# A change to a kernel

A Trainium2 kernel in Tile. Each change is traced through the code before it is run; then its result is given, and at the end why.

## The inputs

From the reference program:

~~~python
D_MODEL = 1024
BATCH = 1
SEQ = 256
DEPTH = 2
MLA_HEADS = 6
MLA_Q_RANK = 384
MLA_KV_RANK = 256
MLA_NOPE = 64
MLA_ROPE = 32
MLA_QK = MLA_NOPE + MLA_ROPE
MLA_V = 64
DIFF_HEADS = 4
DIFF_QK = 64
DIFF_V = 2 * DIFF_QK
GQA_HEADS = 6
GQA_KV_HEADS = 2
GQA_GROUP = GQA_HEADS // GQA_KV_HEADS
GQA_DIM = 64
GRID_W = 64
Q_BLOCK = 128
ROPE_THETA = 10000.0
EPS = 1e-6
FFN_HIDDEN = -(-(8 * D_MODEL) // (3 * 256)) * 256
IN_SIZES = [
    MLA_Q_RANK, MLA_KV_RANK, MLA_ROPE,
    DIFF_HEADS * 2 * DIFF_QK, DIFF_HEADS * 2 * DIFF_QK, DIFF_HEADS * DIFF_V,
    GQA_HEADS * GQA_DIM, GQA_KV_HEADS * GQA_DIM, GQA_KV_HEADS * GQA_DIM,
]
IN_WIDTH = sum(IN_SIZES)
IN_OFFSETS = [int(v) for v in np.cumsum(IN_SIZES)[:-1]]
MIX_WIDTH = MLA_HEADS * MLA_V + DIFF_HEADS * DIFF_V + GQA_HEADS * GQA_DIM
HEAD_DIM = 64
NA_HEADS = 8
NA_WIDTH = NA_HEADS * HEAD_DIM
NA_KH_MAX = 8
NA_KW = 16
NA_QCOLS = 16
NA_KCOLS = NA_QCOLS + NA_KW
SW_HEADS = 8
SW_KV_HEADS = 2
SW_WINDOW = 128
def setup_inputs(seed=0):
    out = dict(first_inputs(seed))
    for name, value in second_inputs(seed + 1).items():
        if name != "x":
            out[name + "_2"] = value
    return out
def setup_inputs(seed=0):
    import zlib
    import numpy as np
    out = dict(_drawn_inputs(seed))
    spreads = {}
    factors = {'mla_q_norm': 8.0,
     'mla_kv_norm': 8.0,
     'mla_q_gain': 8.0,
     'mla_k_gain': 8.0,
     'diff_q_gain': 4.109,
     'diff_k_gain': 3.832,
     'diff_out_gain': 4.325,
     'gqa_q_gain': 8.0,
     'gqa_k_gain': 8.0,
     'ffn_norm': 3.022,
     'emb_ln_g_2': 7.748,
     'emb_ln_b_2': 7.743,
     'b_gate_2': 34.288,
     'na_rpb_2': 8.0,
     'sw_sink_2': 64.0}
    for name, (base, spread) in spreads.items():
        noise = np.random.default_rng([zlib.crc32(name.encode()), seed]).standard_normal(out[name].shape)
        drawn = base * np.exp(spread * noise) if base else spread * noise
        out[name] = __import__('jax').numpy.asarray(drawn.astype(out[name].dtype))
    for name, factor in factors.items():
        out[name] = (out[name] * factor).astype(out[name].dtype)
    return out
~~~

## The kernel

This version passes the check below. Parts that the changes do not touch are left out, as marked.

~~~python
import math
from contextlib import ExitStack
import numpy as np
import concourse.bacc as bacc
import concourse.bass as bass
import concourse.tile as tile
from concourse import mybir
from concourse.bass_utils import run_bass_kernel_spmd
F32 = mybir.dt.float32
F32R = mybir.dt.float32r
I32 = mybir.dt.int32
AF = mybir.ActivationFunctionType
OP = mybir.AluOpType
AX = mybir.AxisListType.X
PSUM = bass.MemoryType.PSUM
D = 1024
L = 2
FF = 2816
FFE = 3584
NE = 8
EPS = 1e-6
LN_EPS = 1e-5
ALPHA = (2 * L) ** 0.25
NEG = -1e30
SLOTS = 128
# ... lines 26 to 47 left out
TABS = _o
CST_W = dict(ident=128, ltri=128, ones=128, iota=128, tie=64)
CST_O = {}
# ... lines 51 to 56 left out
UAHEAD = 9
W1 = (1.0, 0.75, 0.8, 1.0)
W2 = (1.12, 1.12)
class Feed:
    def __init__(self, nc, wsp, rings):
        self.nc, self.wsp, self.rings = nc, wsp, rings
        self.units, self.pieces = [], []
        self.raws, self.tiles = {}, {}
        self.nu = self.np = 0
    def plan(self, W, nk, c0, n, cap=1024, ring="r1", off=0):
# ... lines 67 to 70 left out
        for u in range(0, nk, kk):
            kn = min(kk, nk - u)
            self.units.append((W[u * 128:(u + kn) * 128, c0:c0 + n], kn, n, ring))
            for s in range(0, kn, sk):
                m = min(sk, kn - s)
                self.pieces.append((len(self.units) - 1, s, m, n))
                out.append((len(self.pieces) - 1, off + u + s, m))
        return out
    def load(self, upto):
        while self.nu < min(upto, len(self.units)):
            ap, kn, n, ring = self.units[self.nu]
            if ring not in self.rings:
                return
            raw = self.rings[ring].tile([128, kn, n], F32, name="raw", tag="raw")
            self.nc.sync.dma_start(raw, ap.rearrange("(k p) n -> p k n", p=128))
            self.raws[self.nu] = raw
            self.nu += 1
    def split(self, upto):
        while self.np < min(upto, len(self.pieces)):
            u, s, m, n = self.pieces[self.np]
            self.load(u + UAHEAD)
            if u not in self.raws:
                return
            raw = self.raws[u]
            hi = self.wsp.tile([128, m, n], F32R, name="whi", tag="whi")
            lo = self.wsp.tile([128, m, n], F32R, name="wlo", tag="wlo")
            self.nc.scalar.activation(hi, raw[:, s:s + m], AF.Copy)
            self.nc.vector.tensor_sub(lo, raw[:, s:s + m], hi.bitcast(F32))
# ... lines 99 to 103 left out
def drain(g):
    for _ in g:
        pass
class Fill:
    def __init__(self, gen):
        self.gen, self.spent, self.due, self.done, self.held = gen, 0.0, 0.0, set(), False
    def step(self):
# ... lines 111 to 115 left out
        if isinstance(c, str):
            self.done.add(c)
# ... lines 118 to 124 left out
        self.held = False
        self.due = max(self.due, self.spent)
    def drive(self, main, each):
        for _ in main:
# ... lines 129 to 131 left out
def build(tc, T, out, stop=None):
    with ExitStack() as ctx:
        _build(ctx, tc, T, out, stop)
def _build(ctx, tc, T, out, stop):
    nc = tc.nc
    V, S, P, G = nc.vector, nc.scalar, nc.tensor, nc.gpsimd
    cst = ctx.enter_context(tc.tile_pool(name="cst", bufs=1))
    ring = ctx.enter_context(tc.tile_pool(name="ring", bufs=5))
    wsp = ctx.enter_context(tc.tile_pool(name="wsp", bufs=5))
    sm = ctx.enter_context(tc.tile_pool(name="sm", bufs=4))
    rings = {"r1": ring}
    feed = Feed(nc, wsp, rings)
    X = cst.tile([128, 2, D], F32, name="X")
    xs = T["x"].rearrange("(t p) d -> p t d", p=128)
    nc.sync.dma_start(X[:, 0], xs[:, 0])
    cc = cst.tile([128, CSTS], F32, name="cc")
    S.dma_start(cc, T["cst"])
    nc.sync.dma_start(X[:, 1], xs[:, 1])
    C = {k: cc[:, CST_O[k]:CST_O[k] + w] for k, w in CST_W.items()}
    ident = C["ident"]
    cols = cst.tile([128, L, COLS], F32, name="cols")
    G.dma_start(cols, T["cols"])
    def col(l, k, i=0):
        o = COL_O[k] + i
        return cols[:, l, o:o + 1]
    def brow(dst, name, off, n):
        src = T[name]
        G.dma_start(dst, bass.AP(tensor=src.tensor, offset=src.offset + off, ap=[[0, 128], [1, n]]))
    rows = {}
    def row(l, k):
        return rows[l][:, ROW_O[k]:ROW_O[k] + ROW_W[k]]
    mhalf = cst.tile([128, 32], F32, name="mhalf")
    V.memset(mhalf, -0.5)
    def rsq(src, mul, add, name):
        shp = list(src.shape)
        n = int(np.prod(shp[1:]))
        t = sm.tile(shp, F32, name=name + "v", tag="rsqv")
        V.tensor_scalar(t, src, mul, add, op0=OP.mult, op1=OP.add)
        r = sm.tile(shp, F32, name=name, tag="rsqr")
        mh = mhalf[:, :n]
        if len(shp) == 3:
            mh = mh.rearrange("p (a b) -> p a b", a=shp[1])
        G.tensor_tensor(r, t, mh, op=OP.pow)
        return r
    def bc(ap, n):
        return ap[:, :, None].to_broadcast(list(ap.shape) + [n])
    def bc4(r, n):
        return r[:, :, :, None].to_broadcast(list(r.shape) + [n])
    def split_t(ps, hi, lo, g=None):
        if g is not None:
            S.activation(hi, ps, AF.Copy, scale=g)
            V.scalar_tensor_tensor(lo, ps, g, hi.bitcast(F32), op0=OP.mult, op1=OP.subtract)
        else:
# ... lines 185 to 196 stand in the diff
            return (act.tile([128, m, 256], F32R, name="th", tag="th", bufs=3),
                    act.tile([128, m, 256], F32R, name="tl", tag="tl", bufs=3))
        def xb_t(src, m, th, tl, t, g=None):
            ps = pp.tile([128, m, 128], F32, name="tps", tag="pp")
            for k in range(m):
                P.transpose(ps[:, k], src[:, k * 128:k * 128 + 128], ident)
            ts = slice(t * 128, t * 128 + 128)
            split_t(ps, th[:, :, ts], tl[:, :, ts], g)
        def xb(src, m, g=None):
            th, tl = tpair(m)
            for t in range(2):
                xb_t(src[:, t], m, th, tl, t, g)
            return th, tl
        def xgain(src, m, gain):
            th, tl = tpair(m)
            for k in range(m):
                ps = pp.tile([128, 256], F32, name="tps", tag="pp")
                for t in range(2):
                    P.transpose(ps[:, t * 128:t * 128 + 128], src[:, t, k * 128:k * 128 + 128], ident)
                split_t(ps, th[:, k], tl[:, k], gain(k))
            return th, tl
        def mm3(ps, xt, k, t, hi, lo, first, last):
            xh, xl = xt
            ts = slice(t * 128, t * 128 + 128)
            P.matmul(ps, xh[:, k, ts], hi, start=first, stop=False)
            P.matmul(ps, xh[:, k, ts], lo, start=False, stop=False)
            P.matmul(ps, xl[:, k, ts], hi, start=False, stop=last)
        def lin(xt, plan, n, evac, mid=None, at=8):
            nk = plan[-1][1] + plan[-1][2]
            cost = 6 * n / 2400
            ps = [pp.tile([128, n], F32, name="mmp", tag="pp") for _ in range(2)]
            if mid is None:
                for i, k0, m in plan:
                    hi, lo = feed.get(i)
                    for j in range(m):
                        k = k0 + j
                        for t in range(2):
                            mm3(ps[t], xt[k // 4], k % 4, t, hi[:, j], lo[:, j], k == 0, k == nk - 1)
# ... lines 235 to 238 left out
            for t in range(2):
                for i, k0, m in plan:
                    hi, lo = feed.get(i, plan[0][0] + 5)
                    for j in range(m):
# ... lines 243 to 245 left out
                        mm3(ps[t], xt()[k // 4], k % 4, t, hi[:, j], lo[:, j], k == 0, k == nk - 1)
# ... lines 247 to 250 left out
        def lin_t(xbs, plans, evac, mid=None, at=4, after=None, before=None):
            ps = [[pp.tile([128, 512], F32, name="mmp", tag="pp") for _ in range(2)] for _ in range(2)]
            nb = len(plans)
            def mm(i, xt, t, k, hi, lo, m):
                for j in range(2):
                    js = slice(j * 512, j * 512 + 512)
                    mm3(ps[j][t], xt, k, t, hi[:, 0, js], lo[:, 0, js], i == 0 and k == 0, i == nb - 1 and k == m - 1)
            nxt = xbs[0]()
            for i, plan in enumerate(plans):
                cur = nxt
                m = len(plan)
                if i < nb - 1 and not (i == 0 and mid):
                    for q, (p, k, _) in enumerate(plan):
                        hi, lo = feed.get(p)
# ... lines 265 to 270 left out
                for t in range(2):
                    for q, (p, k, _) in enumerate(plan):
                        hi, lo = feed.get(p, plan[0][0] + 5)
# ... lines 274 to 289 left out
        def headsq(src, nh, d, name):
            o = sm.tile([128, 2, nh], F32, name=name, tag="hssq")
            m = nh if nh * d <= 512 else nh // 2
            for h in range(0, nh, m):
                j = hd.tile([128, 2, m, d], F32, name="hsq", tag="big")
                S.activation(j, src[:, :, h:h + m], AF.Square)
                V.tensor_reduce(o[:, :, h:h + m], j, axis=AX, op=OP.add)
            return o
        class Norm:
            def __init__(self, i, gname=None, goff=0):
                self.i = i
                self.g = tok([128, D], "ng")
                self.r, self.xg, self.st = [None, None], [None, None], [None, None]
                if i is None:
                    brow(self.g, gname, goff, D)
                else:
                    self.b = tok([128, D], "nb_")
                    brow(self.g, "lnrows", i * 2 * D, D)
                    brow(self.b, "lnrows", (i * 2 + 1) * D, D)
            def part(self, t, j):
                js = slice(j * 512, j * 512 + 512)
                if self.i is None:
                    if j == 0:
                        self.xg[t] = tok([128, D], "xg")
                        self.st[t] = sm.tile([128, 2], F32, name="xss", tag="xss")
                    V.tensor_mul(self.xg[t][:, js], X[:, t, js], self.g[:, js])
                    junk = hd.tile([128, 512], F32, name="junk", tag="big")
                    S.activation(junk, X[:, t, js], AF.Square, accum_out=self.st[t][:, j:j + 1])
                else:
                    if j == 0:
                        self.st[t] = sm.tile([128, 2, 6], F32, name="st", bufs=2)
                    V.bn_stats(self.st[t][:, j], X[:, t, js])
            def norm(self, t):
                if self.i is None:
                    o = sm.tile([128, 1], F32, name="xs1", tag="xs1")
                    V.tensor_add(o, self.st[t][:, 0:1], self.st[t][:, 1:2])
                    self.r[t] = rsq(o, 1.0 / D, EPS, "rx")
                    return
                mv = sm.tile([128, 2], F32, name="mv", bufs=2)
                V.bn_aggr(mv, self.st[t])
                r = rsq(mv[:, 1:2], 1.0, LN_EPS, "lnr")
                for j in range(2):
                    js = slice(j * 512, j * 512 + 512)
                    V.scalar_tensor_tensor(X[:, t, js], X[:, t, js], mv[:, 0:1], self.g[:, js],
                                           op0=OP.subtract, op1=OP.mult)
                for j in range(2):
                    js = slice(j * 512, j * 512 + 512)
                    V.scalar_tensor_tensor(X[:, t, js], X[:, t, js], r, self.b[:, js], op0=OP.mult, op1=OP.add)
            def xpose(self, t):
                if t == 0:
                    self.xt = [tpair(4), tpair(4)]
                src = X[:, t] if self.i is not None else self.xg[t]
                for b in range(2):
                    xb_t(src[:, b * 512:b * 512 + 512], 4, *self.xt[b], t)
            def resid(self, j, t, ps):
                js = slice(j * 512, j * 512 + 512)
                V.tensor_add(X[:, t, js], ps, X[:, t, js])
                self.part(t, j)
            def resid2(self, j, t, ps):
                js = slice(j * 512, j * 512 + 512)
                V.scalar_tensor_tensor(X[:, t, js], X[:, t, js], ALPHA, ps, op0=OP.mult, op1=OP.add)
                self.part(t, j)
        def qkT(q, k=None, kcol=None):
            ps = pp.tile([128, 2, 256], F32, name="qtp", tag="pp")
            srcs = [q] if k is None else [q, k]
            n, w = len(srcs), q(0).shape[-1]
# ... lines 356 to 366 left out
        def scores(q, qi, k, ki, rows_):
            sp = pp.tile([128, 2, 256], F32, name="sps", tag="pp")
            for t in range(2):
                ts = slice(t * 128, t * 128 + 128)
# ... lines 371 to 374 left out
        def softmax_e(sp, sc):
            mx = sm.tile([128, 2], F32, name="mx")
# ... lines 377 to 380 left out
            den = sm.tile([128, 2], F32, name="den")
# ... lines 382 to 387 left out
        def softmax_b(sp, bias, sink=None):
            e = hd.tile([128, 2, 258], F32, name="E2", tag="E", bufs=4)
            mx = sm.tile([128, 2], F32, name="mx")
# ... lines 391 to 398 left out
            den = sm.tile([128, 2], F32, name="den")
# ... lines 400 to 456 left out
        def rope(dst, src, tbl, nh, ng, f, pair=False):
# ... lines 458 to 515 left out
        PM = plan_moe(feed, T)
        def ffn(N, plan, M, evac, rstd):
            h = [tok([128, 2, n], "h") for _, n in FC]
            up, down = plan
            def hb(k0, m):
                th, tl = tpair(m)
                for t in range(2):
# ... lines 523 to 526 left out
                    ts = slice(t * 128, t * 128 + 128)
# ... lines 528 to 530 left out
            for ci, (c0, n) in enumerate(FC):
# ... lines 532 to 539 left out
                if ci == 0:
                    drain(lin(lambda: N.xt, up[ci][0], n, evg, lambda: N.xpose(1), 4 if rstd else 8))
                else:
                    drain(lin(N.xt, up[ci][0], n, evg))
                if ci == len(FC) - 1:
                    x0 = xbs[0]()
                drain(lin(N.xt, up[ci][1], n, evu))
            drain(lin_t([lambda: x0] + xbs[1:], down, evac, after=M.norm, before=lambda: M.xpose(0)))
# ... lines 548 to 550 left out
        def layer1(l, N):
# ... lines 552 to 562 left out
            def small():
                lv = row(l, "lam").rearrange("p (a b d) -> p a b d", a=2, b=2)
                lp = sm.tile([128, 2, 64], F32, name="lp", bufs=1)
                V.tensor_mul(lp, lv[:, :, 0], lv[:, :, 1])
                ls = sm.tile([128, 2], F32, name="ls", bufs=1)
                V.tensor_reduce(ls, lp, axis=AX, op=OP.add)
                le = sm.tile([128, 2], F32, name="le", bufs=1)
                S.activation(le, ls, AF.Exp)
                V.tensor_sub(nlam, le[:, 1:2], le[:, 0:1])
                V.tensor_scalar(nlam, nlam, 1.0, -linit, op0=OP.mult, op1=OP.add)
                V.tensor_mul(mcol, col(l, "gq"), col(l, "gk"))
                V.tensor_scalar(dcol, col(l, "dout"), 1.0 - linit, None, op0=OP.mult)
# ... lines 575 to 581 left out
            drain(lin(lambda: N.xt, p["gq"], 384, ev(gq), lambda: N.xpose(1), 4 if l else 8))
            drain(lin(N.xt, p["gkv"], 256, ev(gkv)))
# ... lines 584 to 594 left out
            drain(lin(N.xt, p["cq"], 384, ev(cq)))
# ... lines 596 to 620 left out
            st = {}
# ... lines 622 to 691 left out
            def msm(h):
                return lambda o: softmax_e(scores(o, 0, o, 1, slice(0, 96)), st["sq"][h // 3][:, :, h % 3])
# ... lines 694 to 697 left out
            oss = sm.tile([128, 2, 4], F32, name="oss", bufs=1)
            def dqk(h):
                hs = slice(h * 128, h * 128 + 128)
                return lambda: qkT(lambda t: st["dq"][:, t, hs], lambda t: st["dk"][:, t, hs])
            def dsm(h):
                def f(o):
                    es = [softmax_e(scores(o, 0, o, 1, slice(m * 64, m * 64 + 64)),
                                    st["sdq"][:, :, h * 2 + m]) for m in range(2)]
                    (e0, r0), (e1, r1) = es
                    c1_ = sm.tile([128, 2], F32, name="c1_")
                    V.tensor_scalar(c1_, r1, nlam, None, op0=OP.mult)
                    for t in range(2):
                        V.tensor_scalar(e0[:, t], e0[:, t], r0[:, t:t + 1], None, op0=OP.mult)
                        V.scalar_tensor_tensor(e0[:, t], e1[:, t], c1_[:, t:t + 1], e0[:, t], op0=OP.mult, op1=OP.add)
                    return e0, None
                return f
            def dfin(h):
                mh = mixb[:, :, h * 128:h * 128 + 128]
                def f(o, _):
                    j = hd.tile([128, 2, 128], F32, name="oj", tag="PT")
                    for t in range(2):
                        S.activation(j[:, t], o[:, t], AF.Square, accum_out=oss[:, t, h:h + 1])
                    S.activation(mh, o, AF.Copy)
                    ro = rsq(oss[:, :, h], 1.0 / 128, EPS, "ro")
                    V.tensor_mul(mh, mh, bc(ro, 128))
                return f
            heads = [Head(dqk(h), dsm(h), lambda k, h=h: st["dv"][:, k, h * 128:h * 128 + 128], 128, dfin(h))
# ... lines 725 to 729 left out
            M = st["M"] = Norm(None, "ffn", l * D)
            drain(st["wo"])
            return M
        def mixer(l, N):
            p = P2[l]
            def evs(dst, sc=1.0):
                def f(t, ps):
                    S.activation(dst[:, t], ps, AF.Copy, scale=sc)
                return f
            sq = tok([128, 2, 4, 2, 64], "sqp")
            def evq(t, ps):
                S.activation(sq[:, t].rearrange("p i v d -> p v i d"), ps.rearrange("p (v i d) -> p v i d", v=2, i=4),
                             AF.Copy, scale=0.125)
            skv = tk2([128, 2, 256], "skv")
            nq, nk = tok([128, 2, 512], "nq"), tok([128, 2, 512], "nk")
            drain(lin(lambda: N.xt, p["sq"], 512, evq, lambda: N.xpose(1)))
            drain(lin(N.xt, p["skv"], 256, evs(skv)))
            swm = tk2([128, 2, 256], "swm")
            G.dma_start(swm, T["swm"])
            skr = act.tile([128, 2, 2, 64], F32, name="skr", tag="gkr")
            V.tensor_copy(skr, skv[:, :, :128].rearrange("p t (h d) -> p t h d", h=2))
            for src, nh in ((sq.rearrange("p t i v d -> p t (i v) d"), 8), (skr, 2)):
                a = src[:, :, :, :16]
                t1 = hd.tile([128, 2, nh, 16], F32, name="pr1", tag="big")
                t2 = hd.tile([128, 2, nh, 16], F32, name="pr2", tag="big")
                V.tensor_mul(t1, a, TB["sc"][:, :, None].to_broadcast([128, 2, nh, 16]))
                for hf in range(2):
                    V.tensor_mul(t2[:, :, :, hf * 8:hf * 8 + 8], src[:, :, :, 8 - hf * 8:16 - hf * 8],
                                 TB["ss"][:, :, None, hf * 8:hf * 8 + 8].to_broadcast([128, 2, nh, 8]))
                V.tensor_add(a, t1, t2)
            mixn, mixs = tok([128, 2, 512], "mixn"), tok([128, 2, 512], "mixs")
            gts = []
            def gates(c):
                bg = tk2([128, 512], "bg")
                brow(bg, "b_gate_2", l * 2048 + c * 512, 512)
                gt = tok([128, 2, 512], "gt")
                gts.append(gt)
                yield from lin(N.xt, p["g"][c], 512, lambda t, ps: V.tensor_add(gt[:, t], ps, bg))
            bx = {}
            def fill1():
                yield from lin(N.xt, p["nq"], 512, evs(nq, 0.125))
                yield from lin(N.xt, p["nk"], 512, evs(nk))
                yield "na"
                yield from lin(N.xt, p["nv"], 512, evs(nv))
# ... lines 774 to 781 left out
            for _ in range(3):
# ... lines 783 to 785 left out
            def fin(dst):
                return lambda o, rs: V.tensor_mul(dst, o, bc(rs, dst.shape[-1]))
            def sqk(i, v):
                def f():
                    if kT[0] is None:
                        kT[0] = qkT(lambda t: skr[:, t].rearrange("p h d -> p (h d)"))
                    if v == 0:
                        kT.append(qkT(lambda t: sq[:, t, i].rearrange("p v d -> p (v d)")))
                    return kT[-1]
                return f
            def ssm(h, v):
                return lambda o: softmax_b(scores(o, 0, kT[0], 0, slice(v * 64, v * 64 + 64)), swm,
                                           sink[:, l, h:h + 1])
# ... lines 799 to 801 left out
            nv = tok([128, 2, 512], "nv")
            fill.drive(pipe.run(heads), W2[0])
            qk = {}
            def nqk(pr, v):
                def f():
                    if v == 0:
                        ps_ = slice(pr * 128, pr * 128 + 128)
                        qk[pr] = qkT(lambda t: nq[:, t, ps_], lambda t: nk[:, t, ps_])
                    bias = hd.tile([128, 2, 256], F32, name="nab", tag="nab")
                    G.dma_start(bias, T["nab"][l, pr * 2 + v].rearrange("(t p) k -> p t k", p=128))
                    return qk[pr], bias
                return f
            def nsm(v):
                return lambda o: softmax_b(scores(o[0], 0, o[0], 1, slice(v * 64, v * 64 + 64)), o[1])
# ... lines 816 to 818 left out
            fill.until("na")
            fill.drive(pipe.run(heads[:4]), W2[1])
            fill.until("|nv")
            fill.drive(pipe.run(heads[4:]), W2[1])
            fill.drive(pipe.flush(), W2[1])
            while fill.step():
                pass
            for c in range(2, 4):
                S.activation(gts[c], gts[c], AF.Sigmoid)
            def ev_s(j, t, ps):
                V.tensor_mul(gts[2 + j][:, t], gts[2 + j][:, t], ps)
            def ev_n(j, t, ps):
                V.tensor_mul(gts[j][:, t], gts[j][:, t], ps)
                V.tensor_add(gts[j][:, t], gts[j][:, t], gts[2 + j][:, t])
            g = lin_t([lambda: bx["s"]], p["bs"], ev_s)
            for i, _ in enumerate(g):
                if i == 1:
                    bx["n"] = xb(mixn, 4)
                    if l == L - 1:
                        c2.close()
                        open_ring2()
                    for c in range(2):
                        S.activation(gts[c], gts[c], AF.Sigmoid)
            ut = [tpair(4) for _ in range(2)]
            def ux(b, t):
                xb_t(gts[b][:, t], 4, *ut[b], t)
            drain(lin_t([lambda: bx["n"]], p["bn"], ev_n, before=lambda: ux(0, 0)))
            def second():
                ux(1, 0)
                ux(1, 1)
                return ut[1]
            M = Norm(1 + 2 * l)
            drain(lin_t([lambda: ut[0], second], p["out"], M.resid2, mid=lambda: ux(0, 1), at=2, after=M.norm,
                        before=lambda: M.xpose(0)))
            return M
# ... lines 854 to 860 stand in the diff
        TB = {k: tab[:, :, TAB_O[k]:TAB_O[k] + w] for k, w in TAB_W.items()}
        sink = cst.tile([128, L, 8], F32, name="sink")
        brow(sink, "sink", 0, L * 8)
        for t in range(2):
            for j in range(2):
                N.part(t, j)
            N.norm(t)
        N.xpose(0)
        for l in range(L):
            M = layer1(l, N)
            N = Norm(None, "attn", D) if l == 0 else Norm(0)
            ffn(M, P1[l]["ffn"], N, N.resid, True)
            if stop == f"a{l}":
                return emit()
        if stop == "emb":
            N.xpose(1)
            return emit()
        for l in range(L):
            M = mixer(l, N)
            if stop == f"m{l}":
                M.xpose(1)
                return emit()
            if l == 0:
                N = Norm(2)
                ffn(M, P2[0]["ffn"], N, N.resid2, False)
# ... lines 886 to 942 stand in the diff
    Wg, Wu, Wd = T["moe_w_gate_2"], T["moe_w_up_2"], T["moe_w_down_2"]
    plans = {}
    n0 = len(feed.units)
# ... lines 946 to 952 stand in the diff
        plans["d", e, c] = plan(Wd[e, c * 512:c * 512 + 512], 4, 0, D)
    for i, (e, c) in enumerate(ORDER):
        plans["u", e, c] = [plan(W[e], 8, c * 512, 512) for W in (Wg, Wu)]
        if i:
# ... lines 957 to 1005 stand in the diff
                for t in range(2):
                    P.transpose(ps[:, j, t * 128:t * 128 + 128], Gm[:, t, j].bitcast(F32), ident)
            S.activation(GT, ps, AF.Copy)
            cs = mo.tile([128, 2], F32, name="cs", bufs=2)
            ps = pp.tile([128, 2], F32, name="csp", tag="pp")
            for j in range(2):
                for t in range(2):
                    P.matmul(ps[:, j:j + 1], Gm[:, t, j].bitcast(F32), comb[:, t, e0 + j:e0 + j + 1],
                             start=t == 0, stop=t == 1)
            V.tensor_copy(cs, ps)
            return xg, GT, cs
        disp = {}
# ... lines 1018 to 1024 stand in the diff
                for p, k0, m in plans["u", e, c][i]:
                    hi, lo = feed.get(p)
                    for j in range(m):
                        k = k0 + j
                        a, b = (x[k // 4][:, k % 4, o:o + SLOTS] for x in xg)
                        P.matmul(ps[:, i], a, hi[:, j], start=k == 0, stop=False)
                        P.matmul(ps[:, i], a, lo[:, j], start=False, stop=False)
                        P.matmul(ps[:, i], b, hi[:, j], start=False, stop=k == 7)
            sg = mo.tile([128, 512], F32, name="sg", bufs=2)
            S.activation(sg, ps[:, 0], AF.Silu)
            V.tensor_mul(sg, ps[:, 1], sg)
            return sg
        dn = {}
        def down(e, c, h):
            tp = pp.tile([128, 4, 128], F32, name="htp", tag="pp")
            for k in range(4):
                P.transpose(tp[:, k], h[:, k * 128:k * 128 + 128], ident)
            hh = mo.tile([128, 4, 128], F32R, name="hh", bufs=2)
            hl = mo.tile([128, 4, 128], F32R, name="hl", bufs=2)
            split_t(tp, hh, hl)
            if c == 0:
                dn[e] = dnp.tile([128, 2, 512], F32, name="dn")
            for p, k, _ in plans["d", e, c]:
                hi, lo = feed.get(p)
                st, sp = c == 0 and k == 0, c == NC - 1 and k == 3
                for j in range(2):
                    js = slice(j * 512, j * 512 + 512)
                    P.matmul(dn[e][:, j], hh[:, k], hi[:, 0, js], start=st, stop=False)
                    P.matmul(dn[e][:, j], hh[:, k], lo[:, 0, js], start=False, stop=False)
                    P.matmul(dn[e][:, j], hl[:, k], hi[:, 0, js], start=False, stop=sp)
            if c == NC - 1:
                _, GT, cs = disp[e // 2]
                yh = feed.wsp.tile([128, 2, 512], F32R, name="whi", tag="whi")
                yl = feed.wsp.tile([128, 2, 512], F32R, name="wlo", tag="wlo")
                for j in range(2):
                    split_t(dn[e][:, j], yh[:, j], yl[:, j], cs[:, e % 2:e % 2 + 1])
                for t in range(2):
                    g = GT[:, e % 2, t * 128:t * 128 + 128]
                    for j in range(2):
                        ps = pp.tile([128, 512], F32, name="yp", tag="pp")
                        P.matmul(ps, g, yh[:, j], start=True, stop=False)
                        P.matmul(ps, g, yl[:, j], start=False, stop=True)
                        V.tensor_add(Y[:, t, j * 512:j * 512 + 512], Y[:, t, j * 512:j * 512 + 512], ps)
# ... lines 1068 to 1100 stand in the diff
    c, s = np.cos(ang).astype(np.float32), np.sin(ang).astype(np.float32)
    return np.concatenate([c, c], 1), np.concatenate([-s, s], 1)
def _constants():
    p = np.arange(256)
    mc, ms = _rope_tab(p, 32, 10000.0)
    dc, ds = _rope_tab(p, 64, 10000.0)
    rc, rs = _rope_tab(p // 64, 32, 10000.0)
    cc, cs = _rope_tab(p % 64, 32, 10000.0)
    sc, ss = _rope_tab(p, 16, 500000.0)
    tab = np.concatenate([mc, ms, dc, ds, rc, cc, rs, cs, sc, ss], 1).astype(np.float32)
    tab = np.ascontiguousarray(tab.reshape(2, 128, TABS).transpose(1, 0, 2))
    i = np.arange(128)
    e = np.arange(NE)
    tie = np.broadcast_to((e[None, :] < e[:, None]).reshape(1, 64), (128, 64))
    cst = np.concatenate([np.eye(128), (i[:, None] < i[None, :]), np.ones((128, 128)),
                          np.broadcast_to(i[None], (128, 128)), tie], 1).astype(np.float32)
    q, k = p[:, None], p[None, :]
    swm = np.where(np.abs(q - k) <= 128, 0.0, NEG).astype(np.float32)
    swm = np.ascontiguousarray(swm.reshape(2, 128, 256).transpose(1, 0, 2))
    return tab, cst, swm
def _swap(a, f):
    n = a.shape[-1]
    return a.reshape(a.shape[:-1] + (n // (2 * f), 2, f))[..., ::-1, :].reshape(a.shape)
def _colmajor(a):
    n = a.shape[-1]
    m = -(-n // 128)
    b = np.zeros(a.shape[:-1] + (m * 128,), np.float32)
    b[..., :n] = a
    return np.moveaxis(b.reshape(a.shape[:-1] + (m, 128)), -1, 0)
def prepare(I):
    I = {k: np.asarray(v) for k, v in I.items()}
    tab, cst, swm = _constants()
    A = {}
    mq, mk = I["mla_q_gain"][:, 64:], I["mla_k_gain"][:, 64:]
    A["rows"] = np.concatenate([
        mq, _swap(mq, 16), mk, _swap(mk, 16),
# ... lines 1137 to 1139 left out
    A["sink"] = I["sw_sink_2"]
    pad = np.ones((L, 64), np.float32)
# ... lines 1142 to 1147 left out
    for l in range(L):
        lns += [(I["ln1_g_2"][l], I["ln1_b_2"][l]), (I["ln2_g_2"][l], I["ln2_b_2"][l])]
    A["lnrows"] = np.stack([np.stack(g) for g in lns])
# ... lines 1151 to 1154 left out
    st = np.clip(c - 8, 0, 48)
    ok = (c[None, :] >= st[:, None]) & (c[None, :] < st[:, None] + 16)
    A["nab"] = np.where(ok, I["na_rpb_2"][:, :, dr, dc], np.float32(NEG)).astype(np.float32)
    A["tab"], A["cst"], A["swm"] = tab, cst, swm
# ... lines 1159 to 1162 left out
    for k in ("ffn_w_gate_2", "ffn_w_up_2", "ffn_w_down_2", "moe_router_2", "moe_w_gate_2", "moe_w_up_2",
# ... lines 1164 to 1166 left out
def kernel(**inputs):
    A = prepare(inputs)
    nc = bacc.Bacc("TRN2", target_bir_lowering=False, num_devices=1)
    T = {k: nc.dram_tensor(f"{k}_dram", a.shape, mybir.dt.from_np(a.dtype), kind="ExternalInput").ap()
         for k, a in A.items()}
    out = nc.dram_tensor("out_0_dram", (256, D), F32, kind="ExternalOutput").ap()
    with tile.TileContext(nc) as tc:
        build(tc, T, out)
    res = run_bass_kernel_spmd(nc, [{f"{k}_dram": a for k, a in A.items()}], core_ids=[0])
    return res.results[0]["out_0_dram"].reshape(1, 256, D)
~~~

## The check

Each version is built for the chip and then run in the instruction-level simulator with its race detector on. The run must end, and the outputs must be finite and agree with the reference within bounds. A version can fail by a data race, a semaphore race, a deadlock, NaN or inf, wrong values, a read of memory that it has not written, or a refusal by the build. The simulator fills memory that was never written with NaN and refuses most reads of bytes that still belong to an earlier tile. Tile gives a tile its slot at its first write; tiles of one tag take their slots in the order in which the code first writes them, while other ready work may be reordered; a deadlock over slots is found when the kernel is built. The race detector takes semaphore waits and drains, with what follows from them, as order. Queue order serves between TensorE's matmuls and transposes, except in the row-tile case below; on another engine it does not order a compute instruction's write after an earlier compute instruction's read, whatever the distance. It also counts as data races, when nothing orders them, two engines on one PSUM bank and 32-partition quadrant, reads included; two matmuls from different row tiles of one tiling mode into one bank and quadrant; and two Pool instructions in which different Q7 cores both read or both write the same 16 partitions, the cores being counted from each operand's start partition. A wait on an engine's compute instruction covers its earlier compute instructions. Most reads of SBUF or PSUM bytes last written under another tensor's name are refused, padding included.

## Change 1, to the kernel above

~~~diff
--- before.py
+++ after.py
@@ -185,12 +185,14 @@
             S.activation(hi, ps, AF.Copy)
             V.tensor_sub(lo, ps, hi.bitcast(F32))
     with ExitStack() as c1:
-        act = c1.enter_context(tc.tile_pool(name="act", bufs=1))
+        tokp = c1.enter_context(tc.tile_pool(name="tokp", bufs=11))
+        c3 = c1.enter_context(ExitStack())
+        act = c3.enter_context(tc.tile_pool(name="act", bufs=1))
         c2 = c1.enter_context(ExitStack())
         hd = c2.enter_context(tc.tile_pool(name="hd", bufs=3, side="right"))
-        pp = c1.enter_context(tc.tile_pool(name="pp", bufs=8, space=PSUM))
+        pp = c3.enter_context(tc.tile_pool(name="pp", bufs=8, space=PSUM))
         def tok(shape, name):
-            return act.tile(shape, F32, name=name, tag="tok", bufs=11)
+            return tokp.tile(shape, F32, name=name, tag="tok")
         def tk2(shape, name):
             return act.tile(shape, F32, name=name, tag="tk2", bufs=5)
         def tpair(m):
@@ -854,7 +856,10 @@
         def emit():
             G.dma_start(out.rearrange("(t p) d -> p t d", p=128), X)
         def open_ring2():
-            rings["r2"] = ctx.enter_context(tc.tile_pool(name="ring2", bufs=5, side="right"))
+            rings["r2"] = c1.enter_context(tc.tile_pool(name="ring2", bufs=5, side="right"))
+        wr = cst.tile([128, 8, NE], F32, name="wr")
+        G.dma_start(wr, T["moe_router_2"].rearrange("(k p) e -> p k e", p=128))
+        C["wr"] = wr
         N = Norm(None, "attn", 0)
         tab = cst.tile([128, 2, TABS], F32, name="tab")
         G.dma_start(tab, T["tab"])
@@ -886,57 +891,7 @@
                 if stop == "b0":
                     N.xpose(1)
                     return emit()
-        M.xpose(1)
-        R = route(tc, nc, T, M.xt, C, cst, pp)
-    moe(ctx, tc, nc, T, out, X, R, C, sm, feed, split_t, rsq, PM)
-def route(tc, nc, T, xt, C, mo, pp):
-    V, S, P = nc.vector, nc.scalar, nc.tensor
-    wr = mo.tile([128, 8, NE], F32, name="wr")
-    S.dma_start(wr, T["moe_router_2"].rearrange("(k p) e -> p k e", p=128))
-    lp = pp.tile([128, 2, NE], F32, name="lgp", tag="pp")
-    for t in range(2):
-        ts = slice(t * 128, t * 128 + 128)
-        for k in range(8):
-            P.matmul(lp[:, t], xt[k // 4][0][:, k % 4, ts].bitcast(F32), wr[:, k], start=k == 0, stop=False)
-            P.matmul(lp[:, t], xt[k // 4][1][:, k % 4, ts].bitcast(F32), wr[:, k], start=False, stop=k == 7)
-    lg = mo.tile([128, 2, NE], F32, name="lg")
-    V.tensor_copy(lg, lp)
-    rank = mo.tile([128, 2, NE], F32, name="rank")
-    for t in range(2):
-        cmp = mo.tile([128, NE, NE], F32, name="cmp")
-        eq = mo.tile([128, NE, NE], F32, name="eq")
-        other = lg[:, t][:, None].to_broadcast([128, NE, NE])
-        mine = lg[:, t][:, :, None].to_broadcast([128, NE, NE])
-        V.tensor_tensor(cmp, other, mine, op=OP.is_gt)
-        V.tensor_tensor(eq, other, mine, op=OP.is_equal)
-        V.tensor_mul(eq, eq, C["tie"].rearrange("p (a b) -> p a b", a=NE))
-        V.tensor_add(cmp, cmp, eq)
-        V.tensor_reduce(rank[:, t], cmp, axis=AX, op=OP.add)
-    sel = mo.tile([128, 2, NE], F32, name="sel")
-    V.tensor_scalar(sel, rank, 1.5, None, op0=OP.is_lt)
-    mx = mo.tile([128, 2], F32, name="lmx")
-    V.tensor_reduce(mx, lg, axis=AX, op=OP.max)
-    comb = mo.tile([128, 2, NE], F32, name="comb")
-    V.tensor_sub(comb, lg, mx[:, :, None].to_broadcast([128, 2, NE]))
-    S.activation(comb, comb, AF.Exp)
-    V.tensor_mul(comb, comb, sel)
-    den = mo.tile([128, 2], F32, name="lden")
-    V.tensor_reduce(den, comb, axis=AX, op=OP.add)
-    V.reciprocal(den, den)
-    V.tensor_mul(comb, comb, den[:, :, None].to_broadcast([128, 2, NE]))
-    cp = pp.tile([128, 3, NE], F32, name="cntp", tag="pp")
-    P.matmul(cp[:, 0], C["ltri"], sel[:, 0], start=True, stop=True)
-    P.matmul(cp[:, 1], C["ones"], sel[:, 0], start=True, stop=False)
-    P.matmul(cp[:, 1], C["ltri"], sel[:, 1], start=False, stop=True)
-    P.matmul(cp[:, 2], C["ones"], sel[:, 0], start=True, stop=False)
-    P.matmul(cp[:, 2], C["ones"], sel[:, 1], start=False, stop=True)
-    pos = mo.tile([128, 3, NE], F32, name="pos")
-    V.tensor_copy(pos, cp)
-    cmax = mo.tile([128, 1], F32, name="cmax")
-    V.tensor_reduce(cmax, pos[:, 2], axis=AX, op=OP.max)
-    cmi = mo.tile([128, 1], I32, name="cmi")
-    V.tensor_copy(cmi, cmax)
-    return sel, comb, pos, cmi
+        moe(c1, c3, tc, T, out, X, M, C, cst, sm, tokp, tk2, act, pp, feed, split_t, rsq, PM)
 NC = FFE // 512
 ORDER = [(e, c) for e in range(NE) for c in range(NC)]
 def plan_moe(feed, T):
@@ -946,7 +901,7 @@
     def plan(W, nk, c0, n):
         out = []
         for k in range(0, nk, 2048 // n):
-            ring = "r2" if (len(feed.units) - n0) % 9 < 5 else "r3"
+            ring = "r2" if (len(feed.units) - n0) % 7 < 5 else "r3"
             out += feed.plan(W[k * 128:], 2048 // n, c0, n, 2048, ring, k)
         return out
     def down(e, c):
@@ -957,49 +912,113 @@
             down(*ORDER[i - 1])
     down(*ORDER[-1])
     return plans
-def moe(ctx, tc, nc, T, out, X, R, C, sm, feed, split_t, rsq, plans):
+def moe(ctx, c3, tc, T, out, X, M, C, cst, sm, tokp, tk2, act, pp, feed, split_t, rsq, plans):
+    nc = tc.nc
     V, S, P, G = nc.vector, nc.scalar, nc.tensor, nc.gpsimd
     ident = C["ident"]
-    sel, comb, pos, cmi = R
-    ring3 = ctx.enter_context(tc.tile_pool(name="ring3", bufs=4))
-    feed.rings["r3"] = ring3
+    def small(shape, name):
+        return cst.tile(shape, F32, name=name)
+    wh = cst.tile([128, 8, NE], F32R, name="wh")
+    wl = cst.tile([128, 8, NE], F32R, name="wl")
+    split_t(C["wr"], wh, wl)
+    Xs = [[tokp.tile([128, D], F32R, name="xs", tag="tok") for _ in range(2)] for _ in range(2)]
+    M.xpose(1)
+    for t in range(2):
+        S.activation(Xs[0][t], X[:, t], AF.Copy)
+    lt = pp.tile([NE, 256], F32, name="lgt", tag="pp")
+    for k in range(8):
+        xh, xl = (x[:, k % 4] for x in M.xt[k // 4])
+        P.matmul(lt, wh[:, k], xh, start=k == 0, stop=False)
+        P.matmul(lt, wh[:, k], xl, start=False, stop=False)
+        P.matmul(lt, wl[:, k], xh, start=False, stop=k == 7)
+    for t in range(2):
+        V.tensor_sub(Xs[1][t], X[:, t], Xs[0][t].bitcast(F32))
+    ls = cst.tile([NE, 256], F32, name="lgs")
+    S.activation(ls, lt, AF.Copy)
+    lp = pp.tile([128, 2, NE], F32, name="lgp", tag="pp")
+    for t in range(2):
+        P.transpose(lp[:, t], ls[:, t * 128:t * 128 + 128], ident[:NE, :NE])
+    lg = small([128, 2, NE], "lg")
+    V.tensor_copy(lg, lp)
+    cmp, eq = (tk2([128, 2, NE, NE], n) for n in ("cmp", "eq"))
+    other = lg[:, :, None, :].to_broadcast([128, 2, NE, NE])
+    mine = lg[:, :, :, None].to_broadcast([128, 2, NE, NE])
+    V.tensor_tensor(cmp, other, mine, op=OP.is_gt)
+    V.tensor_tensor(eq, other, mine, op=OP.is_equal)
+    V.tensor_mul(eq, eq, C["tie"].rearrange("p (a b) -> p a b", a=NE)[:, None].to_broadcast([128, 2, NE, NE]))
+    V.tensor_add(cmp, cmp, eq)
+    rank = small([128, 2, NE], "rank")
+    V.tensor_reduce(rank, cmp, axis=AX, op=OP.add)
+    sel = small([128, 2, NE], "sel")
+    V.tensor_scalar(sel, rank, 1.5, None, op0=OP.is_lt)
+    cp = pp.tile([128, 3, NE], F32, name="cntp", tag="pp")
+    P.matmul(cp[:, 0], C["ltri"], sel[:, 0], start=True, stop=True)
+    P.matmul(cp[:, 1], C["ones"], sel[:, 0], start=True, stop=False)
+    P.matmul(cp[:, 1], C["ltri"], sel[:, 1], start=False, stop=True)
+    P.matmul(cp[:, 2], C["ones"], sel[:, 0], start=True, stop=False)
+    P.matmul(cp[:, 2], C["ones"], sel[:, 1], start=False, stop=True)
+    pos = small([128, 3, NE], "pos")
+    V.tensor_copy(pos, cp)
+    comb = small([128, 2, NE], "comb")
+    cmi = cst.tile([128, 1], I32, name="cmi")
+    Y = X
+    def weights():
+        mx = small([128, 2], "lmx")
+        V.tensor_reduce(mx, lg, axis=AX, op=OP.max)
+        V.tensor_sub(comb, lg, mx[:, :, None].to_broadcast([128, 2, NE]))
+        S.activation(comb, comb, AF.Exp)
+        V.tensor_mul(comb, comb, sel)
+        den = small([128, 2], "lden")
+        V.tensor_reduce(den, comb, axis=AX, op=OP.add)
+        V.reciprocal(den, den)
+        V.tensor_mul(comb, comb, den[:, :, None].to_broadcast([128, 2, NE]))
+        cmax = small([128, 1], "cmax")
+        V.tensor_reduce(cmax, pos[:, 2], axis=AX, op=OP.max)
+        V.tensor_copy(cmi, cmax)
+        for t in range(2):
+            S.activation(Y[:, t], X[:, t], AF.Copy, scale=ALPHA)
     ring = feed.rings["r1"]
+    def onehot(Gm, e0, iota):
+        for j in range(2):
+            e = e0 + j
+            for t in range(2):
+                V.tensor_scalar(Gm[:, t, j], iota, pos[:, t, e:e + 1], sel[:, t, e:e + 1],
+                                op0=OP.is_equal, op1=OP.mult)
+    def gather(e0, Gm, pp):
+        pool, tag = (ring, "raw") if e0 % 4 else (tokp, "tok")
+        xg = [[pool.tile([128, 4, 2 * SLOTS], F32R, name="xg", tag=tag) for _ in range(2)] for _ in range(2)]
+        for i in range(2):
+            for k in range(0, 8, 2):
+                ps = pp.tile([128, 2, 256], F32, name="xgp", tag="pp")
+                for j in range(2):
+                    for t in range(2):
+                        P.matmul(ps[:, j], Xs[i][t][:, (k + j) * 128:(k + j) * 128 + 128],
+                                 Gm[:, t].rearrange("p e s -> p (e s)"), start=t == 0, stop=t == 1)
+                dst = xg[i][k // 4][:, k % 4:k % 4 + 2]
+                if k % 4:
+                    V.tensor_copy(dst, ps)
+                else:
+                    S.activation(dst, ps, AF.Copy)
+        return xg
+    Gm = act.tile([128, 2, 2, SLOTS], F32R, name="Gm", tag="tk2", bufs=5)
+    onehot(Gm, 0, C["iota"])
+    first = gather(0, Gm, pp)
+    c3.close()
+    feed.rings["r3"] = ctx.enter_context(tc.tile_pool(name="ring3", bufs=2))
+    feed.load(feed.nu + UAHEAD)
     mo = ctx.enter_context(tc.tile_pool(name="mo", bufs=1))
     gu = ctx.enter_context(tc.tile_pool(name="gu", bufs=2, space=PSUM))
     dnp = ctx.enter_context(tc.tile_pool(name="dnp", bufs=1, space=PSUM))
     pp = ctx.enter_context(tc.tile_pool(name="pp2", bufs=2, space=PSUM))
-    Xh = mo.tile([128, 2, D], F32R, name="Xh")
-    Xl = mo.tile([128, 2, D], F32R, name="Xl")
-    for t in range(2):
-        S.activation(Xh[:, t], X[:, t], AF.Copy)
-        V.tensor_sub(Xl[:, t], X[:, t], Xh[:, t].bitcast(F32))
-    Y = X
-    for t in range(2):
-        V.tensor_scalar(Y[:, t], X[:, t], ALPHA, None, op0=OP.mult)
     def experts(base):
         iota = C["iota"]
         if base:
             iota = mo.tile([128, SLOTS], F32, name="iota2")
             V.tensor_scalar(iota, C["iota"], float(base), None, op0=OP.add)
-        def dispatch(e0):
+        def dispatch(e0, got=None):
             Gm = mo.tile([128, 2, 2, SLOTS], F32R, name="Gm")
-            for j in range(2):
-                e = e0 + j
-                for t in range(2):
-                    V.tensor_scalar(Gm[:, t, j], iota, pos[:, t, e:e + 1], sel[:, t, e:e + 1],
-                                    op0=OP.is_equal, op1=OP.mult)
-            if e0 % 4:
-                xg = [[ring.tile([128, 4, 2 * SLOTS], F32R, name="xg", tag="raw") for _ in range(2)] for _ in range(2)]
-            else:
-                xg = [[mo.tile([128, 4, 2 * SLOTS], F32R, name="xg", bufs=4) for _ in range(2)] for _ in range(2)]
-            for src, dst, eng in ((Xh, xg[0], 0), (Xl, xg[1], 1)):
-                for k in range(0, 8, 2):
-                    ps = pp.tile([128, 2, 256], F32, name="xgp", tag="pp")
-                    for j in range(2):
-                        for t in range(2):
-                            P.matmul(ps[:, j], src[:, t, (k + j) * 128:(k + j) * 128 + 128],
-                                     Gm[:, t].rearrange("p e s -> p (e s)"), start=t == 0, stop=t == 1)
-                    S.activation(dst[k // 4][:, k % 4:k % 4 + 2], ps, AF.Copy)
+            onehot(Gm, e0, iota)
+            xg = got or gather(e0, Gm, pp)
             GT = mo.tile([128, 2, 256], F32R, name="GT", bufs=2)
             ps = pp.tile([128, 2, 256], F32, name="gtp", tag="pp")
             for j in range(2):
@@ -1018,7 +1037,7 @@
         if base:
             plans.update(plan_moe(feed, T))
         def up(e, c):
-            xg, _, _ = disp[e // 2]
+            xg = disp[e // 2][0]
             o = (e % 2) * SLOTS
             ps = gu.tile([128, 2, 512], F32, name="gup")
             for i in range(2):
@@ -1068,33 +1087,42 @@
         pend = None
         for e, c in ORDER:
             if e == 0 and c == 0:
-                disp[0] = dispatch(0)
+                disp[0] = (first,) if not base else dispatch(0)
             if e % 2 and c == NC - 2 and e < NE - 1:
                 disp[e // 2 + 1] = dispatch(e + 1)
             h = up(e, c)
+            if not base and e == 0 and c == 0:
+                weights()
+                disp[0] = dispatch(0, first)
             if pend is not None:
                 down(*pend)
             pend = (e, c, h)
+        if not base:
+            for j in range(2):
+                gb.append(tokp.tile([128, D], F32, name="gb", tag="tok"))
+                src = T["lnrows"]
+                S.dma_start(gb[j], bass.AP(tensor=src.tensor, offset=src.offset + (8 + j) * D,
+                                           ap=[[0, 128], [1, D]]))
         down(*pend)
+    gb = []
     experts(0)
     rv = nc.values_load(cmi[0:1, 0:1], min_val=0, max_val=256)
     with tc.If(rv > SLOTS):
         experts(SLOTS)
-    mv = sm.tile([128, 2, 2], F32, name="mv", bufs=2)
     for t in range(2):
         st = sm.tile([128, 2, 6], F32, name="st", bufs=2)
         for j in range(2):
             V.bn_stats(st[:, j], Y[:, t, j * 512:j * 512 + 512])
-        V.bn_aggr(mv[:, t], st)
-    r = rsq(mv[:, :, 1], 1.0, LN_EPS, "lnr")
-    gb = mo.tile([128, 2, D], F32, name="gb2", tag="Xh")
-    src = T["lnrows"]
-    S.dma_start(gb, bass.AP(tensor=src.tensor, offset=src.offset + 4 * 2 * D, ap=[[0, 128], [1, 2 * D]]))
-    for t in range(2):
-        V.tensor_scalar(Y[:, t], Y[:, t], mv[:, t, 0:1], r[:, t:t + 1], op0=OP.subtract, op1=OP.mult)
-        V.tensor_mul(Y[:, t], Y[:, t], gb[:, 0])
-        V.tensor_add(Y[:, t], Y[:, t], gb[:, 1])
-        nc.sync.dma_start(out[t * 128:t * 128 + 128], Y[:, t])
+        mv = sm.tile([128, 2], F32, name="mv", bufs=2)
+        V.bn_aggr(mv, st)
+        r = rsq(mv[:, 1:2], 1.0, LN_EPS, "lnr")
+        for j in range(2):
+            js = slice(j * 512, j * 512 + 512)
+            V.scalar_tensor_tensor(Y[:, t, js], Y[:, t, js], mv[:, 0:1], gb[0][:, js], op0=OP.subtract, op1=OP.mult)
+        for j in range(2):
+            js = slice(j * 512, j * 512 + 512)
+            V.scalar_tensor_tensor(Y[:, t, js], Y[:, t, js], r, gb[1][:, js], op0=OP.mult, op1=OP.add)
+            nc.sync.dma_start(out[t * 128:t * 128 + 128, js], Y[:, t, js])
 def _rope_tab(pos, dim, theta):
     inv = (1.0 / (np.float32(theta) ** (np.arange(0, dim, 2, dtype=np.float32) / np.float32(dim)))).astype(np.float32)
     ang = pos.astype(np.float32)[:, None] * inv[None, :]
~~~

### Trace

1. The hunks, in order.
- Hunk 1: tag "tok" moves from `act` to its own pool `tokp` (bufs=11, on `c1`); `act` and the PSUM pool `pp` move to a new stack `c3`.
- Hunk 2: `ring2` is entered on `c1`; `wr` [128, 8, 8] is loaded on the GpSimd queue at the start.
- Hunk 3: `route` is removed; `moe` is called inside `c1`.
- Hunk 4: ring choice goes from `% 9 < 5` to `% 7 < 5`.
- Hunk 5: new routing (`wh`, `wl`, `lt`, `ls`, `lp`, `cmp`, `eq`), `Xs` in "tok", `weights`, `onehot`, `gather`, an early `Gm` in "tk2", `c3.close()`, `ring3` with bufs=2, `feed.load`.
- Hunk 6: `up` takes `disp[e // 2][0]`.
- Hunk 7: `first` serves e=0; `weights()` runs after `up(0, 0)`; `gb` becomes two "tok" tiles; the final norm runs per t and per half.

2. Pool order. On the left side the order is `cst`, `ring`, `wsp`, `sm`, `tokp`, `act`. `c3.close()` releases `pp`, then `act`, the top of the left side. `ring3` and `mo` then open above `tokp`. On the right side `c2.close()` frees `hd` before `ring2` opens. At exit `c1` unwinds `pp2`, `dnp`, `gu`, `mo`, `ring3`, `ring2`, then `c2` and `c3` (already closed), then `tokp`. The releases nest properly.

3. SBUF space. A unit of the MoE plan has 2048 floats per partition, 8 KiB. `% 7 < 5` sends five units to `ring2` (bufs=5) and two to `ring3` (bufs=2), so the constant agrees with the pools.
- Before the MoE: 11 "tok" slots as before, at most 4 KiB each ([128, 1024] or [128, 2, 512] floats). `cst` gains `wh`, `wl` (256 B each) and `lgs` (1 KiB) and loses `cmp` and `eq` (256 B each).
- In the MoE, removed: `Xh`, `Xl` 16 KiB, `xg` in `mo` 16 KiB, two `ring3` slots 16 KiB, 48 KiB in all. Added: `tokp` 44 KiB. The peak falls by about 4 KiB less the growth of `cst`.
The layer-phase total cannot be formed, since sizes are left out; growth there is about 1 KiB.

4. PSUM space. `gu` takes 2 × 2 banks, `dnp` 2 banks, `pp2` 2 × 1 bank, 8 in all. They open after `c3.close()` frees the 8 banks of `pp`. Everything allocated from the old `pp` is evacuated before that line.

5. Router matmul. `lt` is [8, 256] floats, 1 KiB of one bank. The stationary `wh[:, k]` is [128, 8], the moving `xh = M.xt[k // 4][0][:, k % 4]` is [128, 256]. For k=0 it is block 0, row 0; for k=5 block 1, row 1; for k=7 block 1, row 3. Columns 0..127 come from `M.xpose(0)` in `mixer`, columns 128..255 from `M.xpose(1)`, which precedes the loop. `start=k == 0` opens the single group. The three products omit only lo × lo, as `mm3` does, and every column of the 256 accumulates all 24 matmuls. On a float32r matmul with 8 output columns, the Trainium skill, "PSUM — Partial Sum Buffer", states only that such matmuls force the full column group while the cleared region follows the written quadrants; `lt` starts at partition 0 and owns its bank, so that is harmless.

6. `split_t(C["wr"], wh, wl)` reads SBUF on ScalarE and VectorE, both inputs starting at partition 0; `wr` is written by its DMA long before. `ls` is written on partitions 0..7 and read as `ls[:, t * 128:...]` on the same eight. Each transpose contracts over 8 partitions with `ident[:NE, :NE]` and writes [128, 8] to `lp[:, t]`. The second start clears bits only; the data of `lp[:, 0]` stay, and nothing accumulates afterwards. Both use row position 0, so no row-tile conflict arises.

7. Ranking. `other[p, t, a, b] = lg[p, t, b]`, `mine[p, t, a, b] = lg[p, t, a]`, `tie[a, b] = b < a`. The reduction over the last axis gives `rank[p, t, a]`. Operands have three free dims. `cmp`, `eq` and the early `Gm` take three of five "tk2" slots; `Gm` is 512 elements, 2 KiB, equal to `tk2([128, 2, 256])`, and earlier "tk2" tiles are finished in `mixer`.

8. Does `weights()` scale `X` before `Xs` is taken? `Xs[0][t]` and `Xs[1][t]` are written before the router's evacuation, and `weights()` is traced later; both accesses are on tile `X`, so Tile orders the write after the reads. `Y` is first accumulated in `down(0, 6, ·)`, after `weights()`. `comb` is first read in `dispatch(0, first)`, on the line after `weights()`. In `experts(SLOTS)` neither is repeated, because of `not base`. Between these, `up(0, 0)` needs only `disp[0][0]`, which `(first,)` supplies.

9. "tok" slots, 11.
- At entry to `moe`: `M.g`, `M.b` are last read in `M.norm`, `gts` in `ux`; all are done. Four `Xs` and four `first` tiles make 8.
- `dispatch(2)` at (1, 5) and `dispatch(6)` at (5, 5) use `ring`, since `e0 % 4` is 2.
- `dispatch(4)` at (3, 5) wants four "tok" tiles: three slots are free, the fourth follows the release of `first`, last read in `up(1, 6)`, earlier in program order. Live: 8.
- `gb` takes two: `Xs` 4 + `gb` 2, with the `xg` of e0=4 last read in `up(5, 6)`. At most 10.
- Inside the `If`: `Xs` 4 and `gb` 2 stay live; `dispatch(0)` adds 4, making 10. `dispatch(4)` needs four with one free and four released after `up(1, 6)`. No cycle forms.

10. Do `xg` tiles in "tok" keep their writers? `gather` with k=0, 2, 4, 6 writes `xg[i][0][:, 0:2]`, `[:, 2:4]`, `xg[i][1][:, 0:2]`, `[:, 2:4]`: all of each tile. Each `ps` is one bank read by one engine, ScalarE for k=0, 4 and VectorE for k=2, 6. Within `ps`, group j=0 finishes (t=0, 1) before j=1 starts. The destination dtype float32r from VectorE out of PSUM is the form of `lo` in `split_t`. One-hot selection of values that are already float32r is exact, so rounding differences between the two engines have nothing to act on.

11. Prefetch. `feed.load(feed.nu + UAHEAD)` issues nine units. Offsets 0..4 went to `ring2` already if `split` reached them; 5 and 6 take `ring3`, 7..11 wait for offsets 0..4, 12 and 13 wait for 5 and 6. These DMAs sit on the sync queue. Units are planned in consumption order (up, then the previous down), and the splits of offsets 0..3 in `up(0, 0)` depend on no later sync instruction. The earlier version had 9 slots for a look-ahead of 9; now DMAs wait in the queue for a release that comes from ScalarE and VectorE splits of earlier units. At the end of `experts(0)` the unit list is exhausted, since the second plan is added inside the `If`, so no load crosses the boundary. The body of `feed.get` is left out.

12. `gb` DMAs on the ScalarE queue read rows 8 and 9 of `lnrows`, offsets 8·D and 9·D, the same 2·D floats as `4 * 2 * D` before. They wait for slots whose readers precede them. The final norm computes (Y − mean) × g, then × r + b; r is per partition, so the product commutes. `st`, `mv` keep shape and bufs=2 as in `Norm`. The four output DMAs cover rows 0..255, columns 0..1023, each after its last write.

13. Weighing. No printed line leaves a read unwritten or a slot cycle closed. The riskiest new accesses are the "tok" tiles held across `tc.If`, closed by the count of 10 in 11 slots, and the in-place scale of `X`, closed by its position after `V.tensor_sub(Xs[1][t], ...)`. A build refusal for space or for the narrow float32r matmul remains possible but is not shown by the code. The forecast is a pass.

Verdict before the run: it passes the check (chance of passing: 69 in 100).

### Result

The version deadlocked.

~~~text
DeadlockException: Deadlock detected!
Tile xg_20502 (needed by I-20494, BassTileConditionalBlock from kernel.py::1110) is waiting for a slot of tag 'tok' of pool 'tokp' (bufs=11); only 6 of that tag's slots are held (by gb_20413, gb_20415, xs_11792, xs_11793, xs_11794, xs_11795), but this control-flow block can't start until as many are free as its body uses.
If the tiles on a line above must be live at the same time, raise bufs= for their tag or give some of them another tag.
  line 1201, in kernel: with tile.TileContext(nc) as tc:
~~~

## Trying a fix

The message says that the `tc.If` block cannot start: of the 11 slots of "tok" in `tokp`, 6 are held, two by `gb` and four by `Xs`, so 5 are free. All six tiles are read after the block starts. The body allocates "tok" tiles twice, four in `dispatch(0)` and four in `dispatch(4)`, and the block must find its body's slots free beforehand. Counting the allocations gives 8 against 5; step 9 credited a release within the body. The new `(tokp, "tok")` choice in `gather` sets the fault off. A repair can keep the body's demand for new "tok" slots within 5. More buffers would need 3 × 4 KiB, and moving only `gb` leaves 7 for 8. Rewriting the four tiles of `first` for each `e0 % 4 == 0` removes the body's demand altogether.

~~~diff
--- before.py
+++ after.py
@@ -985,7 +985,8 @@
                 V.tensor_scalar(Gm[:, t, j], iota, pos[:, t, e:e + 1], sel[:, t, e:e + 1],
                                 op0=OP.is_equal, op1=OP.mult)
-    def gather(e0, Gm, pp):
-        pool, tag = (ring, "raw") if e0 % 4 else (tokp, "tok")
-        xg = [[pool.tile([128, 4, 2 * SLOTS], F32R, name="xg", tag=tag) for _ in range(2)] for _ in range(2)]
+    def gather(e0, Gm, pp, xg=None):
+        if xg is None:
+            pool, tag = (ring, "raw") if e0 % 4 else (tokp, "tok")
+            xg = [[pool.tile([128, 4, 2 * SLOTS], F32R, name="xg", tag=tag) for _ in range(2)] for _ in range(2)]
         for i in range(2):
             for k in range(0, 8, 2):
@@ -1019,5 +1020,5 @@
             Gm = mo.tile([128, 2, 2, SLOTS], F32R, name="Gm")
             onehot(Gm, e0, iota)
-            xg = got or gather(e0, Gm, pp)
+            xg = got or gather(e0, Gm, pp, None if e0 % 4 else first)
             GT = mo.tile([128, 2, 256], F32R, name="GT", bufs=2)
             ps = pp.tile([128, 2, 256], F32, name="gtp", tag="pp")
~~~

`first` now stays live through the block: 4 `Xs`, 4 `first` and 2 `gb` make 10 of 11 slots, and the body asks for no new "tok" slot. `dispatch(4)` rewrites tiles last read in `up(1, 6)`, earlier in program order, so Tile's wait closes no cycle. No space is added. The `ring` tiles in the body have no outside holder. The risk left is a later fault, in the block's other tags or in the run, that the deadlock hid. Chance of passing: 80 in 100.

The patched version passed the check.

The run confirms that the block can start once its body takes no new "tok" slot; it was not run on a chip. The patch cures the fault for the check. In `experts(0)`, `dispatch(4)` now rewrites `first` although three slots are free. "leaves 7 for 8" is not shown: the message prints no demand, only that five free slots do not suffice, so the 3 × 4 KiB is unproven too. Nor is the number of tiles that a body allocates its demand in every case: the body of the patched version also allocates eight "raw" tiles in `ring`, which has five slots, and the block starts.

## Why change 1 failed

The rule that decides the case comes from the message: this control-flow block can't start until as many slots of the tag are free as its body uses, where tiles that already hold their slots, as `Xs` and `first` do in the patched version, need no free ones. The exact count is not printed, but the release inside the body does not bring it down to four. Before the change, these `xg` tiles had a tag of their own in `mo` (bufs=4), with nothing held across the block, and the block started although its body allocated eight of them.

On a chip. The build stops while the instructions are being ordered, so no program exists and nothing reaches a chip.

The trace in hindsight. Step 9 went wrong: "Inside the `If`: `Xs` 4 and `gb` 2 stay live; `dispatch(0)` adds 4, making 10. `dispatch(4)` needs four with one free and four released after `up(1, 6)`. No cycle forms." The holders were named rightly. The step assumed that a control-flow block takes slots tile by tile, as straight-line code does. Step 13 named this place as one of the two riskiest and then closed it with "the count of 10 in 11 slots", which is not the count that decides whether the block can start. In the patched version the held tiles again number 10, but the body allocates none in "tok".

To carry over. When a change moves tiles into a shared tag and some of them stay live across a `tc.If`, subtract those from bufs and compare the remainder with the tiles of that tag that the body allocates. If the remainder covers them all, that tag does not hold the block back. If it does not, and tiles are held across the block, a count that closes only through releases inside the block does not show that the block can start. A tag with nothing held across the block may serve more tiles than it has slots, as `ring` does here.
